# Retuned schedule constants, regrouped output projection, reordered last block of the down product, and a Pool share of the final gain

A Trainium2 kernel in Tile, reviewed for correctness before it was run.

## The reference

~~~python
import math
import jax
import jax.numpy as jnp
from jax import lax
import numpy as np
D_MODEL = 1024
BATCH = 1
SEQ = 1024
DEPTH = 2
ROPE_THETA = 10000.0
NORM_EPS = 1e-6
QBLK = 128
NEG = -1e30
A_HEADS = 6
A_HEAD_DIM = 64
A_CONFIGS = ((128, 1), (512, 4), (2048, 16))
B_HEADS = 6
B_NOPE = 64
B_ROPE = 32
B_V = 64
B_Q_LORA = 384
B_KV_LORA = 128
C_HEADS = 4
C_QK = 32
C_V = 2 * C_QK
C_SUBLN_EPS = 1e-5
A_WIDTH = A_HEADS * A_HEAD_DIM
B_WIDTH = B_HEADS * B_V
C_WIDTH = C_HEADS * C_V
MIX_WIDTH = A_WIDTH + B_WIDTH + C_WIDTH
IN_SPLITS = (A_WIDTH, A_WIDTH, A_WIDTH,
             B_Q_LORA, B_KV_LORA, B_ROPE,
             C_HEADS * 2 * C_QK, C_HEADS * 2 * C_QK, C_WIDTH)
IN_COLS = int(sum(IN_SPLITS))
D_FF = 4 * D_MODEL
kernel_name = "hybrid_dilated_mla_diffattn_block"
def rmsnorm(x, g, eps=NORM_EPS):
    xf = x.astype(jnp.float32)
    y = xf * lax.rsqrt(jnp.mean(xf * xf, axis=-1, keepdims=True) + eps)
    return (y * g.astype(jnp.float32)).astype(x.dtype)
def rope_tables(seq, dim):
    half = dim // 2
    inv = 1.0 / (ROPE_THETA ** (jnp.arange(half, dtype=jnp.float32) / half))
    ang = jnp.arange(seq, dtype=jnp.float32)[:, None] * inv[None, :]
    return jnp.cos(ang), jnp.sin(ang)
def apply_rope(x, cos, sin):
    half = x.shape[-1] // 2
    xf = x.astype(jnp.float32)
    x1, x2 = xf[..., :half], xf[..., half:]
    return jnp.concatenate([x1 * cos - x2 * sin, x1 * sin + x2 * cos], axis=-1).astype(x.dtype)
def to_heads(t, n_heads):
    b, s, _ = t.shape
    return t.reshape(b, s, n_heads, -1).transpose(0, 2, 1, 3)
def from_heads(t):
    b, h, s, d = t.shape
    return t.transpose(0, 2, 1, 3).reshape(b, s, h * d)
def banded_attn(q, k, v, span, scale):
    b, g, n, dh = q.shape
    nb = n // span
    qb = q.reshape(b, g, nb, span, dh)
    kb = k.reshape(b, g, nb, span, dh)
    vb = v.reshape(b, g, nb, span, v.shape[-1])
    def with_prev(t):
        prev = jnp.pad(t[:, :, :-1], ((0, 0), (0, 0), (1, 0), (0, 0), (0, 0)))
        return jnp.concatenate([prev, t], axis=3)
    kk, vv = with_prev(kb), with_prev(vb)
    s = jnp.einsum('bgnqd,bgnkd->bgnqk', qb, kk).astype(jnp.float32) * scale
    qi = jnp.arange(span)[:, None]
    ki = jnp.arange(2 * span)[None, :]
    dist = qi + span - ki
    blk = jnp.arange(nb)[:, None, None]
    valid = (dist >= 0) & (dist <= span) & ((blk > 0) | (ki >= span))
    s = jnp.where(valid, s, NEG)
    lse = jax.nn.logsumexp(s, axis=-1)
    p = jnp.exp(s - lse[..., None])
    out = jnp.einsum('bgnqk,bgnkd->bgnqd', p.astype(v.dtype), vv)
    return out.reshape(b, g, n, -1), lse.reshape(b, g, n)
def dilated_attn(q, k, v, window, dilation, scale):
    b, h, s, dh = q.shape
    span = window // dilation
    unit = dilation * span
    sp = -(-s // unit) * unit
    sub = sp // dilation
    def split(t):
        t = jnp.pad(t, ((0, 0), (0, 0), (0, sp - s), (0, 0)))
        return t.reshape(b, h, sub, dilation, t.shape[-1]).transpose(0, 1, 3, 2, 4).reshape(b, h * dilation, sub, t.shape[-1])
    out, lse = banded_attn(split(q), split(k), split(v), span, scale)
    out = out.reshape(b, h, dilation, sub, -1).transpose(0, 1, 3, 2, 4).reshape(b, h, sp, -1)[:, :, :s]
    lse = lse.reshape(b, h, dilation, sub).transpose(0, 1, 3, 2).reshape(b, h, sp)[:, :, :s]
    return out, lse
def causal_attn(q, k, v, scale, coef):
    b, h, m, s, dq = q.shape
    nb = s // QBLK
    qb = q.reshape(b, h, m, nb, QBLK, dq).transpose(3, 0, 1, 2, 4, 5)
    kpos = jnp.arange(s)
    def one(args):
        qblk, i = args
        sc = jnp.einsum('bhmqd,bhmkd->bhmqk', qblk, k).astype(jnp.float32) * scale
        qpos = i * QBLK + jnp.arange(QBLK)
        sc = jnp.where(kpos[None, :] <= qpos[:, None], sc, NEG)
        p = jnp.einsum('bhmqk,m->bhqk', jax.nn.softmax(sc, axis=-1), coef)
        return jnp.einsum('bhqk,bhkd->bhqd', p.astype(v.dtype), v)
    out = lax.map(one, (qb, jnp.arange(nb)))
    return out.transpose(1, 2, 0, 3, 4).reshape(b, h, s, -1)
def mixer_dilated(qa, ka, va, cos64, sin64):
    q = apply_rope(to_heads(qa, A_HEADS), cos64, sin64)
    k = apply_rope(to_heads(ka, A_HEADS), cos64, sin64)
    v = to_heads(va, A_HEADS)
    scale = A_HEAD_DIM ** -0.5
    outs, lses = [], []
    for window, dilation in A_CONFIGS:
        o, l = dilated_attn(q, k, v, window, dilation, scale)
        outs.append(o)
        lses.append(l)
    w = jax.nn.softmax(jnp.stack(lses, axis=0), axis=0)
    out = jnp.sum(w[..., None].astype(v.dtype) * jnp.stack(outs, axis=0), axis=0)
    return from_heads(out)
def mixer_mla(cq, ckv, kr, q_norm_g, w_uq, kv_norm_g, w_ukv, cos32, sin32):
    b, s, _ = cq.shape
    qf = to_heads(rmsnorm(cq, q_norm_g) @ w_uq, B_HEADS)
    kvf = to_heads(rmsnorm(ckv, kv_norm_g) @ w_ukv, B_HEADS)
    q = jnp.concatenate([qf[..., :B_NOPE], apply_rope(qf[..., B_NOPE:], cos32, sin32)], axis=-1)
    k_rope = jnp.broadcast_to(apply_rope(kr, cos32, sin32)[:, None], (b, B_HEADS, s, B_ROPE))
    k = jnp.concatenate([kvf[..., :B_NOPE], k_rope], axis=-1)
    v = kvf[..., B_NOPE:]
    coef = jnp.ones((1,), jnp.float32)
    out = causal_attn(q[:, :, None], k[:, :, None], v, (B_NOPE + B_ROPE) ** -0.5, coef)
    return from_heads(out)
def mixer_diff(qc, kc, vc, lam_params, subln_g, lam_init, cos32, sin32):
    b, s, _ = qc.shape
    q = apply_rope(qc.reshape(b, s, C_HEADS, 2, C_QK).transpose(0, 2, 3, 1, 4), cos32, sin32)
    k = apply_rope(kc.reshape(b, s, C_HEADS, 2, C_QK).transpose(0, 2, 3, 1, 4), cos32, sin32)
    v = to_heads(vc, C_HEADS)
    lp = lam_params.astype(jnp.float32)
    lam = jnp.exp(jnp.sum(lp[0] * lp[1])) - jnp.exp(jnp.sum(lp[2] * lp[3])) + lam_init
    coef = jnp.stack([jnp.ones((), jnp.float32), -lam])
    out = causal_attn(q, k, v, C_QK ** -0.5, coef)
    out = rmsnorm(out, subln_g, C_SUBLN_EPS) * (1.0 - lam_init)
    return from_heads(out)
def setup_inputs(seed: int = 0) -> dict:
    key = jax.random.key(seed)
    ks = jax.random.split(key, 16)
    def nrm(k, shape, fan):
        return jax.random.normal(k, shape, jnp.float32) * (fan ** -0.5)
    def gain(k, shape):
        return 1.0 + 0.02 * jax.random.normal(k, shape, jnp.float32)
    return {
        "x": jax.random.normal(ks[0], (BATCH, SEQ, D_MODEL), jnp.float32),
        "ln1_g": gain(ks[1], (DEPTH, D_MODEL)),
        "w_in": nrm(ks[2], (DEPTH, D_MODEL, IN_COLS), D_MODEL),
        "mla_q_norm_g": gain(ks[3], (DEPTH, B_Q_LORA)),
        "mla_w_uq": nrm(ks[4], (DEPTH, B_Q_LORA, B_HEADS * (B_NOPE + B_ROPE)), B_Q_LORA),
        "mla_kv_norm_g": gain(ks[5], (DEPTH, B_KV_LORA)),
        "mla_w_ukv": nrm(ks[6], (DEPTH, B_KV_LORA, B_HEADS * (B_NOPE + B_V)), B_KV_LORA),
        "diff_lambda": 0.1 * jax.random.normal(ks[7], (DEPTH, 4, C_QK), jnp.float32),
        "diff_subln_g": gain(ks[8], (DEPTH, C_V)),
        "w_o": nrm(ks[9], (DEPTH, MIX_WIDTH, D_MODEL), MIX_WIDTH),
        "ln2_g": gain(ks[10], (DEPTH, D_MODEL)),
        "w_up": nrm(ks[11], (DEPTH, D_MODEL, D_FF), D_MODEL),
        "w_down": nrm(ks[12], (DEPTH, D_FF, D_MODEL), D_FF),
        "final_g": gain(ks[13], (D_MODEL,)),
    }
def reference(x, ln1_g, w_in, mla_q_norm_g, mla_w_uq, mla_kv_norm_g, mla_w_ukv,
              diff_lambda, diff_subln_g, w_o, ln2_g, w_up, w_down, final_g):
    s = x.shape[1]
    cos64, sin64 = rope_tables(s, A_HEAD_DIM)
    cos32, sin32 = rope_tables(s, C_QK)
    split_idx = [int(v) for v in np.cumsum(IN_SPLITS)[:-1]]
    for layer in range(DEPTH):
        lam_init = 0.8 - 0.6 * math.exp(-0.3 * layer)
        h = rmsnorm(x, ln1_g[layer])
        proj = h @ w_in[layer]
        qa, ka, va, cq, ckv, kr, qc, kc, vc = jnp.split(proj, split_idx, axis=-1)
        out_a = mixer_dilated(qa, ka, va, cos64, sin64)
        out_b = mixer_mla(cq, ckv, kr, mla_q_norm_g[layer], mla_w_uq[layer],
                          mla_kv_norm_g[layer], mla_w_ukv[layer], cos32, sin32)
        out_c = mixer_diff(qc, kc, vc, diff_lambda[layer], diff_subln_g[layer], lam_init, cos32, sin32)
        mixed = jnp.concatenate([out_a, out_b, out_c], axis=-1)
        x = x + mixed @ w_o[layer]
        u = rmsnorm(x, ln2_g[layer]) @ w_up[layer]
        x = x + jnp.square(jax.nn.relu(u)) @ w_down[layer]
    return rmsnorm(x, final_g)
_drawn_inputs = setup_inputs
def setup_inputs(seed=0):
    import zlib
    import numpy as np
    out = dict(_drawn_inputs(seed))
    spreads = {}
    factors = {'ln1_g': 3.273,
     'mla_q_norm_g': 8.0,
     'mla_kv_norm_g': 8.0,
     'diff_subln_g': 5.413,
     'final_g': 2.725}
    for name, (base, spread) in spreads.items():
        noise = np.random.default_rng([zlib.crc32(name.encode()), seed]).standard_normal(out[name].shape)
        drawn = base * np.exp(spread * noise) if base else spread * noise
        out[name] = jnp.asarray(drawn.astype(out[name].dtype))
    for name, factor in factors.items():
        out[name] = (out[name] * factor).astype(out[name].dtype)
    return out
~~~

## The kernel before

This version passed the check below.

Parts that the change does not touch are left out, as marked.

~~~python
import heapq
import math
from contextlib import ExitStack
import numpy as np
import concourse.bass as bass
import concourse.tile as tile
from concourse import mybir
from concourse._compat import with_exitstack
F32 = mybir.dt.float32
F32R = mybir.dt.float32r
I32 = mybir.dt.int32
AF = mybir.ActivationFunctionType
ALU = mybir.AluOpType
AX = mybir.AxisListType
P = 128
S = 1024
D = 1024
NT = 8
DEPTH = 2
DFF = 4096
IN = 2464
QA, KA, VA, CQ, CKV, KR, QC, KC, VC = 0, 384, 768, 1152, 1536, 1664, 1696, 1952, 2208
SC_A = 64 ** -0.5
SC_B = 96 ** -0.5
SC_C = 32 ** -0.5
BIG = 3.0e38
SLOTS = {'ht': (4096, 8), 'hs': (4096, 2), 'qkv': (12288, 2), 'big': (4096, 3), 'mx': (2048, 2), 'w': (2048, 16), 'p2': (2048, 2), 'pw': (4096, 5), 'stk': (4096, 9), 'tmp': (2048, 3), 'pp': (2048, 5), 'oo': (2048, 2), 'ms': (2048, 2)}
BANKS = {'s': 6, 'pt': 3, 'o': 2, 'x': 3, 'c': 6, 'l': 4, 'v': 3, 'f': 5, 'j': 8, 'u': 8, 't': 4, 'd': 8}
RANKS = (0, -10, 0, 0, 100)
LATE = 3700
RU = 'oo'
WB = -140
PG = (0, 3)
CHUNKS = ("A0", "C0", "C1", "A1", "A2")
SHARE = (3.0, 7.5, 7.5, 10.0)
WEIGHT = (0.794, 1.089, 1.186)
SPAN = (0.5, 0.7, 0.2, 0.7, 0.9)
PLAN = ((-1.3, 7), (9.8, 15), (14.3, 22.7), (22.7, 30.5), (31.2, 37.2), (37.5, 38.9), (40, 46.2), (45.5, 54.7), (58, 62.9), (62.3, 66))
LAG = 3
DEEP = 6000.0
WAYS = {'lnorm': 's', 'lend': 'v', 'hi': 'g', 'hiact': 's', 'lo': 'vg', 'lop': 'g', 'evac': 'sv', 'norm': 'g', 'osum': 's', 'oadd': 'g', 'lsc': 'gs', 'rope': 'v', 'sq': 's', 'fadd': 'gv', 'fhi': 'sg', 'flo': 'vg', 'fnorm': 'sg', 'fevac': 'sv', 'fsnap': 's', 'fsq': 'sv'}
SHARED = 0.5
BLOCKS = (0, 4, 8, 12, 15)
ORDER = (6, 5, 7, 4, 3, 1, 2)
MIX = {6: 'ht', 0: 'ht', 7: 'ht', 1: 'ht', 2: 'stk', 3: 'stk', 4: 'hs', 5: 'stk'}
AHEAD = 5
LEAD = 2
EARLY = 3
EARLY_AT = 0
XB = -40
NB = (0, 0)
XR = 1
LN = ((0, 1), (2, 3), (4, 5), (6,), (7,))
HT = ('p2', 'mx', 'oo', 'ms')
DT = (('p2', 'mx', 'oo', 'ms'), ('w',) * 4, ('w',) * 4, ('w',) * 4)
TC_ARGS = dict(schedule_with_timeline_sim=True)
ENGINES = {"tensor": "PE", "vector": "DVE", "scalar": "Activation", "gpsimd": "Pool", "sync": "SP"}
HOP = {"gpsimd": 190.0, "scalar": 200.0, "tensor": 200.0, "vector": 210.0, "sync": 200.0}
HOPS = {("gpsimd", "vector"): 70.0, ("scalar", "gpsimd"): 180.0, ("scalar", "tensor"): 280.0, ("scalar", "vector"): 150.0,
        ("vector", "tensor"): 256.0, ("scalar", "scalar"): 153.0, ("vector", "vector"): 90.0, ("gpsimd", "gpsimd"): 90.0,
        ("tensor", "tensor"): 0.0}
def _shape_of(pattern, shape, sizes):
    def parse(side):
        out, cur = [], None
        for w in side.replace("(", " ( ").replace(")", " ) ").split():
            if w == "(":
                cur = []
            elif w == ")":
                out.append(cur)
                cur = None
            elif cur is not None:
                cur.append(w)
            else:
                out.append([w])
        return out
    left, right = [parse(x) for x in pattern.split("->")]
    n = dict(sizes)
    for grp, d in zip(left, shape):
        known = math.prod(n[w] for w in grp if w in n)
        for w in grp:
            if w not in n:
                n[w] = d // known
    return tuple(math.prod(n[w] for w in grp) for grp in right)
class View:
    def __init__(self, base, shape, chain=(), box=None, dt=None, dims=None):
        self.base, self.shape, self.chain, self.box, self.dt = base, tuple(shape), chain, box, dt
        self.dims = dims
    def __getitem__(self, ix):
        full = ix if isinstance(ix, tuple) else (ix,)
        if Ellipsis in full:
            k = full.index(Ellipsis)
# ... lines 92 to 94 left out
        for ax, (d, i) in enumerate(zip(self.shape, full)):
            lo, hi = i.indices(d)[:2] if isinstance(i, slice) else (i, i + 1)
            if self.dims is not None:
                b, at = self.dims[ax], self.box[self.dims[ax]][0]
                box[b] = (at + lo, at + hi)
            if isinstance(i, slice):
                shape.append(hi - lo)
                dims.append(None if self.dims is None else self.dims[ax])
        return View(self.base, shape, self.chain + (("__getitem__", (ix,), {}),), tuple(box), self.dt, None if self.dims is None else dims)
    def rearrange(self, pattern, **kw):
        return View(self.base, _shape_of(pattern, self.shape, kw), self.chain + (("rearrange", (pattern,), kw),), self.box, self.dt)
    def bitcast(self, dt):
        return View(self.base, self.shape, self.chain + (("bitcast", (dt,), {}),), self.box, dt, self.dims)
    def unsqueeze(self, d):
        return View(self.base, self.shape[:d] + (1,) + self.shape[d:], self.chain + (("unsqueeze", (d,), {}),), self.box, self.dt)
    def broadcast_to(self, shape):
        return View(self.base, shape, self.chain + (("broadcast_to", (shape,), {}),), self.box, self.dt)
    def real(self):
        r = self.base.made
        for f, a, k in self.chain:
            r = getattr(r, f)(*a, **k)
        return r
class Noted:
    def __init__(self, pool, shape, dt, tag, bufs, name, psum):
        self.pool, self.shape, self.dt, self.tag, self.bufs, self.name, self.psum = pool, shape, dt, tag, bufs, name, psum
        self.made, self.acc, self.left, self.end = None, [], 0, 0.0
    def make(self):
        if self.made is None:
            kw = dict(tag=self.tag, bufs=1 if self.psum else self.bufs) if self.tag else {}
            self.made = self.pool.tile(list(self.shape), self.dt, name=self.name, **kw)
class Engine:
    def __init__(self, rec, name):
        self.rec, self.name = rec, name
    def __getattr__(self, method):
        return lambda *a, **k: self.rec.note(self.name, method, a, k)
class Op:
    def __init__(self, ways, costs, one, deps, after, tiles, fresh, rank):
# ... lines 132 to 134 left out
class Recorder:
    def __init__(self, nc):
        self.nc, self.ops, self.bias, self.tags = nc, [], 0, {}
        for e in ENGINES:
            setattr(self, e, Engine(self, e))
    def tile(self, pool, shape, dt, name, tag=None, bufs=1, psum=False):
        return View(Noted(pool, tuple(shape), dt, tag, bufs, name, psum), shape, (), tuple((0, d) for d in shape), dt, list(range(len(shape))))
    def note(self, eng, method, args, kw):
        return self.either((eng, method, args, kw))
    def either(self, *ways):
        eng, method, args, kw = ways[0]
        one = eng if len(ways) == 1 else None
        outs = [kw[k] for k in ("out", "accum_out") if k in kw]
        ins = [v for k, v in kw.items() if k not in ("out", "accum_out")] + list(args[0 if "out" in kw else 1:])
        if "out" not in kw:
            outs.insert(0, args[0])
        i, deps, after, tiles, fresh = len(self.ops), set(), set(), [], []
        for v, wr in [(v, False) for v in ins] + [(v, True) for v in outs]:
            if not isinstance(v, View):
                continue
            t = v.base
            box = None if t.psum and eng == "tensor" and wr else v.box
            box = box or tuple((0, d) for d in t.shape)
            if not t.acc and t.tag and t not in fresh:
                fresh.append(t)
            keep = []
            assert wr or any(w and all(x[0] < y[1] and y[0] < x[1] for x, y in zip(b, box)) for b, j, w in t.acc), t.name
            for b, j, w in t.acc:
                if j != i and t.psum and (one is None or self.ops[j].one != one):
                    deps.add(j)
                if (w or wr) and all(x[0] < y[1] and y[0] < x[1] for x, y in zip(b, box)):
                    if j != i:
                        deps.add(j)
                    if wr and all(y[0] <= x[0] and x[1] <= y[1] for x, y in zip(b, box)):
                        continue
                keep.append((b, j, w))
            if wr or t.name != "ident":
                t.acc = keep + [(box, i, wr)]
            if t not in tiles:
                tiles.append(t)
                t.left += 1
                if t in fresh or not t.tag:
                    t.first = i
                else:
                    after.add(t.first)
        for t in fresh:
            self.tags.setdefault((id(t.pool), t.tag), []).append(t)
        costs = {w[0]: self.cost(*w, ins, outs) for w in ways}
        op = Op({w[0]: w for w in ways}, costs, one, deps, after - deps, tiles, fresh, i + self.bias)
        two = (args[1], args[3]) if method == "scalar_tensor_tensor" else (kw.get("in0"), kw.get("in1"))
        wide = [v for v in two if isinstance(v, View) and not v.base.psum]
        banks = any(isinstance(v, View) and v.base.psum for v in ins + outs)
        op.port["gpsimd"] = 120.0
        if len(wide) > 1 or not banks and method in ("tensor_scalar", "tensor_copy", "tensor_single_scalar"):
            op.port["vector"] = 60.0
        self.ops.append(op)
    @staticmethod
    def cost(eng, method, args, kw, ins, outs):
        n = math.prod(outs[0].shape[1:])
        ptr = any(isinstance(v, View) and math.prod(v.shape[1:]) == 1 for v in ins) and n > 1
        if eng == "tensor":
            return 0.835 * n + 2.7 if method == "transpose" else 0.4297 * n + 6.5
        if eng == "scalar":
            psum = any(isinstance(v, View) and v.base.psum for v in ins)
            return (50 if psum else 92) + 0.835 * n + 93 * ptr + 93 * ("accum_out" in kw)
        if eng == "gpsimd":
            return (150 + 2.15 * n) if method == "tensor_tensor" else (160 + 0.832 * n + 83 * ptr)
        if eng == "vector":
            if method == "tensor_reduce":
                n = math.prod(ins[0].shape[1:])
            return 69 + 1.04 * n + (120 if method == "scalar_tensor_tensor" and n > 8 else 60) * ptr
        return 650.0 if all(isinstance(v, View) and v.base.tag for v in (args[0], args[1])) else 475.0
    def order(self):
        ops = self.ops
# ... lines 209 to 228 left out
        offered = [False] * n
        psums = [k for k, v in self.tags.items() if v[0].psum]
        held = {k: 0 for k in psums}
        banks = {z: 0.0 for z in range(8)}
        def room(t):
            k = (id(t.pool), t.tag)
            if held[k] >= t.bufs:
                return None
            kept = sum(1 for q in psums if q != k and not held[q] and turn[q] < len(self.tags[q]) and self.tags[q][turn[q]].first < t.first)
            return sorted(banks.values())[0] if len(banks) > kept else None
        def heads():
            return [first[self.tags[q][turn[q]]] for q in psums if turn[q] < len(self.tags[q])]
        def offer(i):
# ... lines 242 to 244 left out
            for t in ops[i].fresh:
                k = (id(t.pool), t.tag)
                if self.tags[k][turn[k]] is not t:
                    return
                got = room(t) if t.psum else min(slots[k], default=None)
                if got is None:
                    return
# ... lines 252 to 255 left out
        def top(heap, e):
            while heap and ops[heap[0][1]].way not in (None, e):
                heapq.heappop(heap)
            return heap
# ... lines 260 to 262 left out
        while True:
# ... lines 264 to 332 left out
            for u in users[i]:
                waits[u] -= 1
                at[u] = max(at[u], end + HOPS.get((e, next(iter(ops[u].ways))), HOP[e]))
                if not waits[u]:
                    again.append(u)
            for u in behind[i]:
                waits[u] -= 1
                at[u] = max(at[u], t0)
                if not waits[u]:
                    again.append(u)
            for u in again:
# ... lines 344 to 365 left out
):
    nc = Recorder(tc.nc)
    cp = ctx.enter_context(tc.tile_pool(name="cp", bufs=1))
    pool = ctx.enter_context(tc.tile_pool(name="pool", bufs=1))
    sm = ctx.enter_context(tc.tile_pool(name="sm", bufs=16))
    psum = ctx.enter_context(tc.tile_pool(name="psum", bufs=1, space=bass.MemoryType.PSUM))
    dram = ctx.enter_context(tc.tile_pool(name="dram", bufs=1, space=bass.MemoryType.DRAM))
    def tl(tag, shape, name, dt=F32):
        assert 4 * math.prod(shape[1:]) <= SLOTS[tag][0]
        return nc.tile(pool, shape, dt, name, tag, SLOTS[tag][1])
    def b4(shape, name, dt=F32):
        return tl("big", shape, name, dt)
    def bank(tag, name):
        return nc.tile(psum, [P, 512], F32, name, tag, BANKS[tag], True)
# ... lines 380 to 386 left out
    def st(name, n=16):
        return nc.tile(sm, [P, 16], F32, name, "st", 16)
    def one(shape, name, bufs=2):
        return nc.tile(sm, shape, F32, name, name, bufs)
    LETTER = {"s": "scalar", "v": "vector", "g": "gpsimd"}
    def copy(kind, o, i, scale=None):
# ... lines 393 to 400 left out
        nc.either(*ways)
    def pair(kind, o, a, b, op):
        nc.either(*[(LETTER[z], "tensor_tensor", (), dict(out=o, in0=a, in1=b, op=op)) for z in WAYS[kind]])
    def hi_pool(o, i, scale=None):
# ... lines 405 to 428 left out
    ident = nc.tile(cp, [P, P], F32, "ident")
    nc.sync.dma_start(ident, c_ident)
    xl_dram = nc.tile(dram, [S, D], F32, "xl_dram")
    x_dram = nc.tile(dram, [S, D], F32, "x_dram")
    hc_dram = nc.tile(dram, [7, 16, P, 512], F32, "hc_dram")
    hp_dram = nc.tile(dram, [2 * (16 - BLOCKS[-1]), P, S], F32, "hp_dram")
    hl_dram = nc.tile(dram, [DEPTH * NT, P, D], F32, "hl_dram")
    cq_dram = nc.tile(dram, [DEPTH * S, 512], F32, "cq_dram")
    mix_dram = nc.tile(dram, [DEPTH * D, S], F32, "mix_dram")
# ... lines 438 to 441 left out
    def newton(y, v, w):
# ... lines 443 to 448 left out
        for _ in range(3):
# ... lines 450 to 454 left out
            nc.vector.scalar_tensor_tensor(y, a, 1.5, y, ALU.add, ALU.mult)
    def rope(t3, u, cos, s1, s2, h):
        pair("rope", u[..., 0:h], t3[..., h:], s1, ALU.mult)
        pair("rope", u[..., h:], t3[..., 0:h], s2, ALU.mult)
        pair("rope", t3, t3, cos, ALU.mult)
        pair("rope", t3, t3, u, ALU.add)
    def sumsq(acc, src, nm, n=D, kind="sq"):
        junk = tl("pw" if n > 512 else "ms", [P, n], f"jk_{nm}")
        ways = {"s": ("scalar", "activation", (junk, src, AF.Square), dict(accum_out=acc)),
                "v": ("vector", "tensor_tensor_reduce", (), dict(out=junk, in0=src, in1=src, scale=1.0, scalar=0.0, op0=ALU.mult, op1=ALU.add, accum_out=acc))}
        nc.either(*[ways[z] for z in WAYS[kind]])
    def split(src, nm, scale=None, shape=None):
        shape = shape or [P, 512]
        h = tl("w", shape, f"h_{nm}", F32R)
# ... lines 469 to 475 left out
    for L in range(DEPTH):
# ... lines 477 to 576 left out
        def chunk(ci, bp):
# ... lines 578 to 592 left out
            cur, n = {}, 416 if bp is None else 512
            def part(t, k):
                if k == 0:
                    cur["hl"] = tl("hs", [P, 8, P], f"hs_{L}_{ci}_{t}", F32R)
# ... lines 597 to 667 left out
        def scores(hd, g):
# ... lines 669 to 671 left out
            def piece(i, mi, z, c0, m):
                W = (i + 1) * P
# ... lines 674 to 699 left out
            for i in (2 * g, 2 * g + 1):
                for mi in range(len(maps)):
                    W = (i + 1) * P
# ... lines 703 to 763 left out
        def prep_a(h):
# ... lines 765 to 770 left out
            k2s = tl("stk", [P, S], f"k2s_{nm}", F32R)
            def two(src):
                def f(o, ts_):
                    hi_pool(o[:, :, 0:64], src[:, ts_, c])
# ... lines 775 to 925 left out
        def prep_c(h):
# ... lines 927 to 931 left out
            if par == 0:
                cst[i] = one([P, NT, 2, 2], "tot")
            tot = cst[i]
            sts_ = {w: [tl("stk", [P, S], f"{w}s_{nm}{m}", F32R) for m in range(2)] for w in "qk"}
            maps = [([(sts_["q"][m], sts_["k"][m])], cst["nlam"]) for m in range(2)]
            c = slice(64 * par, 64 * par + 64)
            def two(src):
                def f(o, ts_):
                    o4 = o.rearrange("p t (m z d) -> p t m z d", m=2, z=2)
# ... lines 941 to 945 left out
            def rows(w):
                m0, m1 = sts_[w]
                def f(cs, pt):
                    hi_act(m0[:, cs], pt)
                    if cs.start:
                        move = lambda d, r, s_, q: nc.sync.dma_start(d[r:r + q].bitcast(F32), m0[s_:s_ + q].bitcast(F32))
                        move(m1, 0, 64, 64)
                        if w == "q":
# ... lines 954 to 960 left out
                return f
            k = turned(f"k{nm}", two(kc), rows("k"))
            q = turned(f"q{nm}", two(qc), rows("q"))
            bl = zipped(k[0], k[1], q[0], q[1])
            def fin(g, o):
# ... lines 966 to 970 left out
                box = []
                def norm():
                    pt = bank("c", f"ct_{nm}_{g}")
                    for t in range(4):
                        nc.tensor.transpose(pt[:, t * P:(t + 1) * P], of[:, t * P:(t + 1) * P], ident)
                    sq = tl("ms", [P, 8, 64], f"csq_{nm}_{g}")
                    nc.scalar.activation(sq.rearrange("p a b -> p (a b)"), pt, AF.Square)
                    nc.vector.tensor_reduce(out=r[:, 0:8], in_=sq, axis=AX.X, op=ALU.add)
                    ri = one([P, 8], "ci")
                    nc.vector.reciprocal(ri.rearrange("p (a b) -> p a b", b=2), tot[:, 4 * g:4 * g + 4, 0, :])
                    nc.vector.tensor_tensor(out=r[:, 0:8], in0=r[:, 0:8], in1=ri, op=ALU.mult)
                    nc.vector.tensor_tensor(out=r[:, 0:8], in0=r[:, 0:8], in1=ri, op=ALU.mult)
                    rstd_of(r[:, 8:16], r[:, 0:8], 64, 1e-5, 8, f"c{nm}{g}")
                    nc.vector.tensor_tensor(out=r[:, 8:16], in0=r[:, 8:16], in1=ri, op=ALU.mult)
                    nc.vector.tensor_tensor(out=sq, in0=pt.rearrange("p (a b) -> p a b", b=64),
                                            in1=r[:, 8:16].unsqueeze(2).broadcast_to([P, 8, 64]), op=ALU.mult)
                    box.append(sq)
                def back():
                    sq = box[0]
                    pb = bank("c", f"cb_{nm}_{g}")
                    for t in range(4):
                        nc.tensor.transpose(pb[:, t * P:(t + 1) * P], sq[:, 2 * t:2 * t + 2, :].rearrange("p a b -> p (a b)"), ident)
                    hi_act(of, pb)
                    mix_out(6 + i, g, of)
                later.extend([(SPAN[3], norm), (SPAN[4], back)])
            return bl, dict(P={}, tot=[tot[:, :, m, par:par + 1] for m in range(2)], maps=maps, mask=mask_c, scale=SC_C, nm=nm, v=make_v(vc[:, :, 64 * par:64 * par + 64], par, nm), fin=fin)
        xs = [None] * NT
        groups = [(6, 0), (7, 1), (2, 3, 4), (5,)]
        def project_load(gi):
            ws, mx = [], []
            if gi == 0:
                for t in range(NT):
                    xs[t] = x_tile(t, f"xr_{L}_{t}")
                    src = x[0] if L == 0 else xl_dram
                    nc.sync.dma_start(xs[t], src[t * P:(t + 1) * P, :])
            for f in groups[gi]:
                sc = cst["sg2"] if f >= 6 else None
                ws.append([split(w_o[L, f * P:(f + 1) * P, z * 512:(z + 1) * 512], f"wo_{L}_{f}_{z}", sc) for z in range(2)])
                tag = MIX[f]
                mh = tl(tag, [P, S], f"mixh_{L}_{f}", F32R)
                ml = tl(tag, [P, S], f"mixl_{L}_{f}", F32R)
                for z in range(2):
                    cs = slice(z * 512, (z + 1) * 512)
                    raw = tl("pp", [P, 512], f"mixr_{L}_{f}_{z}")
                    nc.sync.dma_start(raw, mix_dram[L * D + f * P:L * D + (f + 1) * P, cs])
                    hi_pool(mh[:, cs], raw)
                    lo_dve(ml[:, cs], raw, mh[:, cs])
                mx.append((mh, ml))
            return ws, mx
        def project_mm(o, t, c, ws, mx, start, stop):
            ts_ = slice(t * P, (t + 1) * P)
            for fi in range(len(mx)):
                mm3(o, mx[fi][0][:, ts_], mx[fi][1][:, ts_], ws[fi][c][0], ws[fi][c][1], start and fi == 0, stop and fi == len(mx) - 1)
        def project_add(o, t, c):
            cs = slice(c * 512, (c + 1) * 512)
            nc.vector.tensor_tensor(out=xs[t][:, cs], in0=o, in1=xs[t][:, cs], op=ALU.add)
        def project(gi):
            box = []
            def part(t, c):
                o = bank("f", f"po_{L}_{gi}_{t}_{c}")
                project_mm(o, t, c, *box[0], True, True)
                project_add(o, t, c)
            return [(0, lambda: box.append(project_load(gi)))] + [(1296, lambda t=t, c=c: part(t, c)) for t in range(NT) for c in range(2)]
        units = [(prep_a if ci[0] == "A" else prep_c, 2 * int(ci[1]) + j) for ci in CHUNKS for j in range(2)]
        units += [(prep_b, h) for h in range(6)]
        later = []
        def take(bl, part):
            goal = part * sum(c for c, _ in bl) + 1
            out = []
            while bl and goal > 0:
                goal -= bl[0][0]
                out.append(bl.pop(0))
            return out
        def spread(main, extra):
            keyed = []
            for z, (bl, k0, k1) in enumerate(main + extra):
                tot, at = sum(c for c, _ in bl) or 1, 0
                for c, f in bl:
                    keyed.append((k0 + (k1 - k0) * (at + c / 2) / tot, len(keyed), f, min(z, 3)))
                    at += c
            for k, f in later:
                keyed.append((k, len(keyed), f, 4))
            later.clear()
            for _, _, f, kind in sorted(keyed, key=lambda x: x[:2]):
                nc.bias = RANKS[kind]
                f()
            nc.bias = 0
        def last_chunk():
            bl, out = chunk(CHUNKS[4], None), []
            lat = latents()
            out.append(bl.pop(0))
            for t in range(NT):
                out += bl[8 * t:8 * t + 8]
                if t >= LAG:
                    out.append(lat.pop(0))
            return out + lat
        beside = [(make(), s0, s1) for make, (s0, s1) in zip((
            lambda: chunk(CHUNKS[1], 0), lambda: chunk(CHUNKS[2], 1), lambda: chunk(CHUNKS[3], 2), last_chunk,
            shared_b, lambda: pair_b(0), lambda: pair_b(1), lambda: pair_b(2), lambda: project(0), lambda: project(1)), PLAN)]
        def upto(x):
            i = int(x)
            n = lambda j: WEIGHT["ACB".index(units[min(j // 4, 15)][0].__name__[5].upper())] * SHARE[j % 4]
            return sum(n(j) for j in range(i)) + (x - i) * n(i) if x > 0 else x * 10.0
        def aside(x):
# ... lines 1075 to 1084 left out
        for n in range(len(units)):
            for g in range(4):
                bl, pre = scores(hds[n], g), []
                if n + 1 < len(units):
# ... lines 1089 to 1092 left out
                    if g >= first:
                        pre = take(prep, 1 / (4 - g))
                spread([(bl, SPAN[0] if g == 0 else 0, SPAN[1] if g == 3 else 1), (values(*pend) if pend else [], 0, 1), (pre, SPAN[2], 1)], aside(n * 4 + g))
                pend = (hds[n], g)
        spread([(values(*pend), 0, 1)], aside(64))
        spread([], aside(65))
        assert not any(bl for bl, _, _ in beside) and not later
        g2 = cols(ln2_g[L], 8, "g2")
        most, last = project_load(2), project_load(3)
        po_ = {}
        for t in range(4):
# ... lines 1104 to 1119 left out
        XTAG = {1: "ht", 2: "ht", 3: "stk", 5: "stk"}
# ... lines 1121 to 1151 left out
        UT, JUNK = ("hs", "hs", "big", "pw", "pw"), 2
# ... lines 1153 to 1232 left out
        def up_b(p):
# ... lines 1234 to 1241 left out
            up_parts(p, 6, s2)
            pair("fadd", s2, a12, s2, ALU.subtract)
            up_parts(p, 3, s2)
            s3 = up_sum(p, 3, a11, a21, ALU.subtract)
# ... lines 1246 to 1263 left out
            hq = {(0, 0): h11, (0, 1): m1, (1, 0): h12, (1, 1): h22}
            if p >= BLOCKS[-1]:
                for (t, f), v in hq.items():
                    nc.sync.dma_start(hp_dram[2 * (p - BLOCKS[-1]) + f, :, t * 512:(t + 1) * 512], v)
                return
            b11, b12, b21, b22 = h11, m1, h12, h22
# ... lines 1270 to 1274 left out
            keep(4, b22)
            pair("fadd", c1, b21, b22, ALU.add)
            keep(5, c1)
            pair("fadd", c2, c1, b11, ALU.subtract)
            keep(6, c2)
            pair("fadd", c3, b11, b21, ALU.subtract)
            keep(7, c3)
            c4 = tl("pp", [P, 512], f"hc_{L}_{p}_3")
            pair("fadd", c4, b12, c2, ALU.subtract)
            keep(3, c4)
        for p in range(AHEAD):
# ... lines 1286 to 1289 left out
                if z < 16:
                    up_a(z)
        PAT = ("ht",) * 8 + ("pw",) * 5
        seq = [0]
        def two(nm):
            seq[0] += 1
            return tl(PAT[(seq[0] - 1) % len(PAT)], [P, 2, 512], nm, F32R)
        acc = {i: [tl("stk", [P, 2, 512], f"acc_{L}_{i}_{h}") for h in range(2)] for i in (6, 5, 1)}
        first, dn_w = True, {}
        def dn_load(p):
            for f in range(2):
                for z in range(2):
                    q = tl(DT[p % len(DT)][2 * f + z], [P, 512], f"wd_{L}_{p}_{f}_{z}")
                    r = (2 * p + f) * P
                    nc.sync.dma_start(q, w_down[L, r:r + P, z * 512:(z + 1) * 512])
                    dn_w[p, f, z] = q
        TT = ("stk", "stk", "stk", "hs")
        for b0, b1 in zip(BLOCKS, BLOCKS[1:]):
            dn_t = {}
            for p in range(b0, b1):
                dn_load(p)
            for i in ORDER:
                if first and i == ORDER[XR]:
                    xs = [None] * NT
                    for t in range(NT):
                        xs[t] = x_tile(t, f"xd_{L}_{t}")
                        nc.sync.dma_start(xs[t], x_dram[t * P:(t + 1) * P, :])
                ab = []
                for p in range(b0, b1):
                    raw = tl(HT[p % 4] if first and i == ORDER[0] else "pp", [P, 512], f"hr_{L}_{p}_{i}")
                    nc.sync.dma_start(raw, hc_dram[i - 1, p])
                    a, b = two(f"ha_{L}_{p}_{i}"), two(f"hb_{L}_{p}_{i}")
                    hi_lo(a[:, 0], a[:, 1], raw)
                    b11, b12, b21, b22 = [dn_w[p, f, z] for f in range(2) for z in range(2)]
                    if i == 6:
                        dn_t[p] = tl(TT[p - b0], [P, 2, 512], f"wt_{L}_{p}")
                    if i in (4, 5, 6, 7):
                        t3, t2 = dn_t[p][:, 0], dn_t[p][:, 1]
                    if i == 6:
                        pair("fadd", t3, b22, b12, ALU.subtract)
                        pair("fadd", t2, t3, b11, ALU.add)
                    if i == 4:
                        pair("fadd", t2, b21, t2, ALU.subtract)
                    t1 = None
                    if i == 5:
                        t1 = tl("tmp", [P, 512], f"wt1_{L}_{p}")
                        pair("fadd", t1, b12, b11, ALU.subtract)
                    hi_lo(b[:, 0], b[:, 1], {1: b11, 2: b21, 3: b22, 5: t1}[i] if i in (1, 2, 3, 5) else t3 if i == 7 else t2)
                    ab.append((a, b))
                for t in range(4):
                    if i in (6, 5, 1):
                        o = bank("d", f"pd_{L}_{b0}_{i}_{t}")
                        if i == 6 and t == 0:
                            pd_ = {}
                    else:
                        o = pd_[{7: 6, 4: 6, 3: 5, 2: 1}[i], t]
                    if i in (6, 5, 1):
                        pd_[i, t] = o
                    ts_ = slice(t * P, (t + 1) * P)
                    for n, (a, b) in enumerate(ab):
                        mm3(o, a[:, 0, ts_], a[:, 1, ts_], b[:, 0], b[:, 1], n == 0 and i in (6, 5, 1), n == len(ab) - 1)
                    if i in (6, 5, 1):
                        to = acc[i][t // 2][:, t % 2]
                    else:
                        to = {7: xs[t + 4][:, 512:], 4: xs[t + 4][:, 0:512], 3: xs[t][:, 512:], 2: xs[t][:, 0:512]}[i]
                    if first and i in (6, 5, 1):
                        copy("fsnap", to, o)
                    else:
                        plus(to, o, to)
                    if b1 == BLOCKS[-1] and i == 1:
                        a6, a5, a1 = [acc[z][t // 2][:, t % 2] for z in (6, 5, 1)]
                        pair("fadd", xs[t + 4][:, 0:512], xs[t + 4][:, 0:512], a1, ALU.add)
                        pair("fadd", a5, a5, a1, ALU.add)
                        pair("fadd", xs[t + 4][:, 512:], xs[t + 4][:, 512:], a5, ALU.add)
                        pair("fadd", a1, a1, a6, ALU.add)
                        pair("fadd", xs[t][:, 512:], xs[t][:, 512:], a1, ALU.add)
            first = False
        ys = {}
        def last_sum(t, w, z):
            if z == 0:
                ys[w] = st(f"fsq_{t}")
            junk = tl("pw", [P, D], f"jk_f{t}")
            nc.scalar.activation(junk, xs[t], AF.Square, accum_out=ys[w][:, z:z + 1])
            ys[t, 0] = tl("ht", [P, D], f"y_{t}")
            for c in range(2):
                cs = slice(c * 512, (c + 1) * 512)
                nc.vector.tensor_tensor(out=ys[t, 0][:, cs], in0=xs[t][:, cs], in1=gf[:, cs], op=ALU.mult)
        def last_norm(ts):
            sq, n = ys[ts], len(ts)
            rstd_of(sq[:, 2:2 + n], sq[:, 0:n], D, 1e-6, n, f"fin{ts[0]}")
            for z, t in enumerate(ts):
                for c in range(2):
                    cs = slice(c * 512, (c + 1) * 512)
                    copy("lnorm" if t < 6 or c == 0 else "lend", ys[t, 0][:, cs], ys[t, 0][:, cs], sq[:, 2 + z:3 + z])
                    nc.sync.dma_start(out[0, t * P:(t + 1) * P, cs], ys[t, 0][:, cs])
        if L == DEPTH - 1:
            gf = tl("hs", [P, D], "gf")
            nc.sync.dma_start(gf, bcast_row(final_g, D))
        hp, wp = [], []
        for f in range(2 * BLOCKS[-1], 32):
            a, b = two(f"hpa_{L}_{f}"), two(f"hpb_{L}_{f}")
            a, b = [v.rearrange("p a b -> p (a b)") for v in (a, b)]
            for z in range(2):
                cs = slice(z * 512, (z + 1) * 512)
                raw = tl("pp", [P, 512], f"hpr_{L}_{f}_{z}")
                nc.sync.dma_start(raw, hp_dram[f - 2 * BLOCKS[-1], :, cs])
                copy("fhi", a[:, cs], raw)
                pair("flo", b[:, cs], raw, a[:, cs].bitcast(F32), ALU.subtract)
            hp.append((a, b))
            wp.append([split(w_down[L, f * P:(f + 1) * P, z * 512:(z + 1) * 512], f"wd_{L}_{f}_{z}") for z in range(2)])
        for t in range(NT):
            ts_ = slice(t * P, (t + 1) * P)
            for z in range(2):
                o = bank("d", f"pdl_{L}_{t}_{z}")
                cs = slice(z * 512, (z + 1) * 512)
                for f in range(len(hp)):
                    mm3(o, hp[f][0][:, ts_], hp[f][1][:, ts_], wp[f][z][0], wp[f][z][1], f == 0, f == len(hp) - 1)
                nc.vector.tensor_tensor(out=xs[t][:, cs], in0=o, in1=xs[t][:, cs], op=ALU.add)
            if L == DEPTH - 1:
                ts = next(g for g in LN if t in g)
                last_sum(t, ts, ts.index(t))
                if t == ts[-1]:
# ... lines 1412 to 1415 left out
_INS = ["x", "ln1_g", "w_in", "mla_q_norm_g", "mla_w_uq", "mla_kv_norm_g", "mla_w_ukv", "diff_lambda",
        "diff_subln_g", "w_o", "ln2_g", "w_up", "w_down", "final_g"]
_OUTS = [((1, S, D), "float32")]
def _constants():
# ... lines 1420 to 1426 left out
    q = np.arange(P)[:, None, None]
    b = np.arange(NT)[None, :, None]
    k = np.arange(P)[None, None, :]
    dist = (NT - 1 - b) * P + q - k
    mult = (dist <= 128).astype(np.int64) + ((dist % 4 == 0) & (dist <= 512)) + (dist % 16 == 0)
    mult = np.where(dist >= 0, mult, 0)
# ... lines 1433 to 1436 left out
def kernel(**inputs):
# ... lines 1438 to 1442 left out
    nc = _bacc.Bacc("TRN2", target_bir_lowering=False, num_devices=1)
    arrays, args = {}, []
    given = [(n, _np.ascontiguousarray(inputs[n])) for n in _INS]
    given += [(f"const{i}", c) for i, c in enumerate(_constants())]
    for name, a in given:
        arrays[f"in_{name}_dram"] = a
        args.append(nc.dram_tensor(f"in_{name}_dram", a.shape, _mybir.dt.from_np(a.dtype), kind="ExternalInput").ap())
    for i, (shape, dtype) in enumerate(_OUTS):
        dt = _mybir.dt.from_np(_np.dtype(dtype))
        args.append(nc.dram_tensor(f"out_{i}_dram", shape, dt, kind="ExternalOutput").ap())
# ... lines 1453 to 1458 left out
~~~

## The change

The change shortens the tail of each layer. The last block of the Winograd-style down projection runs its seven products in its own order (`LORDER`). The closing sums of the saved products are spread over that block, each issued as soon as its product arrives. The first output-projection pass takes four row groups for one column half at a time, which halves the evacuations and adds. The ordering model's port costs, biases and plan are refitted, and part of the final gain multiply moves to Pool.

~~~diff
--- before.py
+++ after.py
@@ -25,33 +25,36 @@
 SC_C = 32 ** -0.5
 BIG = 3.0e38
 SLOTS = {'ht': (4096, 8), 'hs': (4096, 2), 'qkv': (12288, 2), 'big': (4096, 3), 'mx': (2048, 2), 'w': (2048, 16), 'p2': (2048, 2), 'pw': (4096, 5), 'stk': (4096, 9), 'tmp': (2048, 3), 'pp': (2048, 5), 'oo': (2048, 2), 'ms': (2048, 2)}
 BANKS = {'s': 6, 'pt': 3, 'o': 2, 'x': 3, 'c': 6, 'l': 4, 'v': 3, 'f': 5, 'j': 8, 'u': 8, 't': 4, 'd': 8}
-RANKS = (0, -10, 0, 0, 100)
-LATE = 3700
+RANKS = (-6, -10, -7, 0, 163)
+LATE = 3785
 RU = 'oo'
-WB = -140
+WB = -141
 PG = (0, 3)
 CHUNKS = ("A0", "C0", "C1", "A1", "A2")
-SHARE = (3.0, 7.5, 7.5, 10.0)
-WEIGHT = (0.794, 1.089, 1.186)
-SPAN = (0.5, 0.7, 0.2, 0.7, 0.9)
-PLAN = ((-1.3, 7), (9.8, 15), (14.3, 22.7), (22.7, 30.5), (31.2, 37.2), (37.5, 38.9), (40, 46.2), (45.5, 54.7), (58, 62.9), (62.3, 66))
+SHARE = (3.0, 7.5, 7.5, 9.65)
+WEIGHT = (0.758, 1.061, 1.301)
+SPAN = (0.46, 0.65, 0.32, 0.73, 0.84)
+PLAN = ((-1.1, 6.5), (9.8, 15), (14.3, 22.7), (22.7, 30.5), (31.1, 37.2), (37.5, 39.2), (40, 46.2), (45.5, 54.1), (58, 62.7), (61.2, 66))
 LAG = 3
 DEEP = 6000.0
-WAYS = {'lnorm': 's', 'lend': 'v', 'hi': 'g', 'hiact': 's', 'lo': 'vg', 'lop': 'g', 'evac': 'sv', 'norm': 'g', 'osum': 's', 'oadd': 'g', 'lsc': 'gs', 'rope': 'v', 'sq': 's', 'fadd': 'gv', 'fhi': 'sg', 'flo': 'vg', 'fnorm': 'sg', 'fevac': 'sv', 'fsnap': 's', 'fsq': 'sv'}
+WAYS = {'lgain': 'g', 'lnorm': 's', 'lend': 'v', 'hi': 'g', 'hiact': 's', 'lo': 'vg', 'lop': 'g', 'evac': 'sv', 'norm': 'g', 'osum': 's', 'oadd': 'g', 'lsc': 'gs', 'rope': 'v', 'sq': 's', 'fadd': 'gv', 'fhi': 'sg', 'flo': 'vg', 'fnorm': 'sg', 'fevac': 'sv', 'fsnap': 's', 'fsq': 'sv'}
 SHARED = 0.5
 BLOCKS = (0, 4, 8, 12, 15)
+LORDER = (1, 2, 6, 7, 4, 5, 3)
+LSUM = 6
 ORDER = (6, 5, 7, 4, 3, 1, 2)
 MIX = {6: 'ht', 0: 'ht', 7: 'ht', 1: 'ht', 2: 'stk', 3: 'stk', 4: 'hs', 5: 'stk'}
 AHEAD = 5
 LEAD = 2
 EARLY = 3
 EARLY_AT = 0
-XB = -40
-NB = (0, 0)
+XB = 192
+NB = (-121, 4)
 XR = 1
-LN = ((0, 1), (2, 3), (4, 5), (6,), (7,))
+LG = (0, 1)
+LN = ((0, 1), (2, 3), (4, 5), (6, 7))
 HT = ('p2', 'mx', 'oo', 'ms')
 DT = (('p2', 'mx', 'oo', 'ms'), ('w',) * 4, ('w',) * 4, ('w',) * 4)
 TC_ARGS = dict(schedule_with_timeline_sim=True)
 ENGINES = {"tensor": "PE", "vector": "DVE", "scalar": "Activation", "gpsimd": "Pool", "sync": "SP"}
@@ -180,10 +183,9 @@
         for t in fresh:
             self.tags.setdefault((id(t.pool), t.tag), []).append(t)
         costs = {w[0]: self.cost(*w, ins, outs) for w in ways}
         op = Op({w[0]: w for w in ways}, costs, one, deps, after - deps, tiles, fresh, i + self.bias)
-        two = (args[1], args[3]) if method == "scalar_tensor_tensor" else (kw.get("in0"), kw.get("in1"))
-        wide = [v for v in two if isinstance(v, View) and not v.base.psum]
+        wide = [v for v in ins if isinstance(v, View) and not v.base.psum and math.prod(v.shape[1:]) > 1]
         banks = any(isinstance(v, View) and v.base.psum for v in ins + outs)
         op.port["gpsimd"] = 120.0
         if len(wide) > 1 or not banks and method in ("tensor_scalar", "tensor_copy", "tensor_single_scalar"):
             op.port["vector"] = 60.0
@@ -994,19 +996,22 @@
                     mix_out(6 + i, g, of)
                 later.extend([(SPAN[3], norm), (SPAN[4], back)])
             return bl, dict(P={}, tot=[tot[:, :, m, par:par + 1] for m in range(2)], maps=maps, mask=mask_c, scale=SC_C, nm=nm, v=make_v(vc[:, :, 64 * par:64 * par + 64], par, nm), fin=fin)
         xs = [None] * NT
-        groups = [(6, 0), (7, 1), (2, 3, 4), (5,)]
+        groups = [(6, 0, 7, 1), (6, 0, 7, 1), (2, 3, 4), (5,)]
+        early = []
         def project_load(gi):
-            ws, mx = [], []
+            ws, mx = [], early if gi < 2 else []
             if gi == 0:
                 for t in range(NT):
                     xs[t] = x_tile(t, f"xr_{L}_{t}")
                     src = x[0] if L == 0 else xl_dram
                     nc.sync.dma_start(xs[t], src[t * P:(t + 1) * P, :])
             for f in groups[gi]:
                 sc = cst["sg2"] if f >= 6 else None
-                ws.append([split(w_o[L, f * P:(f + 1) * P, z * 512:(z + 1) * 512], f"wo_{L}_{f}_{z}", sc) for z in range(2)])
+                ws.append([split(w_o[L, f * P:(f + 1) * P, z * 512:(z + 1) * 512], f"wo_{L}_{f}_{z}", sc) if gi in (z, 2, 3) else None for z in range(2)])
+                if gi == 1:
+                    continue
                 tag = MIX[f]
                 mh = tl(tag, [P, S], f"mixh_{L}_{f}", F32R)
                 ml = tl(tag, [P, S], f"mixl_{L}_{f}", F32R)
                 for z in range(2):
@@ -1029,9 +1034,9 @@
             def part(t, c):
                 o = bank("f", f"po_{L}_{gi}_{t}_{c}")
                 project_mm(o, t, c, *box[0], True, True)
                 project_add(o, t, c)
-            return [(0, lambda: box.append(project_load(gi)))] + [(1296, lambda t=t, c=c: part(t, c)) for t in range(NT) for c in range(2)]
+            return [(0, lambda: box.append(project_load(gi)))] + [(2724, lambda t=t: part(t, gi)) for t in range(NT)]
         units = [(prep_a if ci[0] == "A" else prep_c, 2 * int(ci[1]) + j) for ci in CHUNKS for j in range(2)]
         units += [(prep_b, h) for h in range(6)]
         later = []
         def take(bl, part):
@@ -1307,9 +1312,9 @@
         for b0, b1 in zip(BLOCKS, BLOCKS[1:]):
             dn_t = {}
             for p in range(b0, b1):
                 dn_load(p)
-            for i in ORDER:
+            for i in ORDER if b1 != BLOCKS[-1] else LORDER:
                 if first and i == ORDER[XR]:
                     xs = [None] * NT
                     for t in range(NT):
                         xs[t] = x_tile(t, f"xd_{L}_{t}")
@@ -1355,15 +1360,18 @@
                     if first and i in (6, 5, 1):
                         copy("fsnap", to, o)
                     else:
                         plus(to, o, to)
-                    if b1 == BLOCKS[-1] and i == 1:
+                    if b1 == BLOCKS[-1] and i in (1, 5, 6):
                         a6, a5, a1 = [acc[z][t // 2][:, t % 2] for z in (6, 5, 1)]
-                        pair("fadd", xs[t + 4][:, 0:512], xs[t + 4][:, 0:512], a1, ALU.add)
-                        pair("fadd", a5, a5, a1, ALU.add)
-                        pair("fadd", xs[t + 4][:, 512:], xs[t + 4][:, 512:], a5, ALU.add)
-                        pair("fadd", a1, a1, a6, ALU.add)
-                        pair("fadd", xs[t][:, 512:], xs[t][:, 512:], a1, ALU.add)
+                        if i == 1:
+                            pair("fadd", xs[t + 4][:, 0:512], xs[t + 4][:, 0:512], a1, ALU.add)
+                        if i == LORDER[-2]:
+                            pair("fadd", a5, a5, a1, ALU.add)
+                            pair("fadd", xs[t + 4][:, 512:], xs[t + 4][:, 512:], a5, ALU.add)
+                        if i == LSUM:
+                            pair("fadd", a1, a1, a6, ALU.add)
+                            pair("fadd", xs[t][:, 512:], xs[t][:, 512:], a1, ALU.add)
             first = False
         ys = {}
         def last_sum(t, w, z):
             if z == 0:
@@ -1372,9 +1380,9 @@
             nc.scalar.activation(junk, xs[t], AF.Square, accum_out=ys[w][:, z:z + 1])
             ys[t, 0] = tl("ht", [P, D], f"y_{t}")
             for c in range(2):
                 cs = slice(c * 512, (c + 1) * 512)
-                nc.vector.tensor_tensor(out=ys[t, 0][:, cs], in0=xs[t][:, cs], in1=gf[:, cs], op=ALU.mult)
+                pair("lgain" if t in LG else "lend", ys[t, 0][:, cs], xs[t][:, cs], gf[:, cs], ALU.mult)
         def last_norm(ts):
             sq, n = ys[ts], len(ts)
             rstd_of(sq[:, 2:2 + n], sq[:, 0:n], D, 1e-6, n, f"fin{ts[0]}")
             for z, t in enumerate(ts):
~~~

## The check

The check is the build for the chip, then a run in the instruction-level simulator with its race detector on. The run must end, and the outputs must be finite and agree with the reference within bounds. The ways it can end:

A. it passes
B. a data race: two accesses to the same memory (SBUF, PSUM or DRAM) that nothing orders, a PSUM bank conflict among them
C. a semaphore race: a wait that different increments can meet, or an increment or clear that is not ordered with a wait and can change what the wait sees
D. deadlock or hang: instructions wait on each other for ever, whether the build finds the cycle, the simulator stops, or the run times out
E. NaN or inf turns up in an output or on the way
F. wrong values: finite, but they differ from the reference by more than the check allows
G. a read of memory that was never written or still holds another tile's data, or an access out of bounds
H. the build refuses the kernel: no space, an operand or instruction that the hardware rules do not allow, or a check of the builder such as low-precision accumulation
I. the chip stops the program with an error

## The review, before the run

**Closing sums of the down product (least trust).** The operands fix the algebra:
- `keep(5, c1)` holds H21+H22, `keep(6, c2)` subtracts H11, and `keep(7, c3)` is H11−H21.
- `t3 = b22 - b12`, `t2 = t3 + b11`, and product 4 uses `b21 - t2`.

This is Winograd's scheme:
- C11 = P1+P2
- C21 = P1+P6+P7+P4
- C22 = P1+P6+P7+P5
- C12 = P1+P6+P5+P3

Products 7 and 4 take `o = pd_[{7: 6, 4: 6, 3: 5, 2: 1}[i], t]`. Their start flag is `n == 0 and i in (6, 5, 1)`, so it is false and they add onto P6 in the bank. The Trainium skill's page "PSUM — Partial Sum Buffer" says a matmul without the first flag accumulates where an earlier one wrote. The evacuation of 7 therefore adds P6+P7 to `xs[t + 4][:, 512:]`. That quarter still needs exactly P1+P5.

The old tail ran `a5 += a1`, added `a5` to C22, and only then ran `a1 += a6`. The new tail hangs these steps on `i`, with `LORDER = (1, 2, 6, 7, 4, 5, 3)` and `LSUM = 6`. For each t:
- i=1: C21 += a1, where a1 = P1. Correct.
- i=6 (`i == LSUM`): `a1 += a6`, so a1 = P1+P6. Then C12 += a1. Correct, since P5+P3 arrives at i=3.
- i=5 (`i == LORDER[-2]`): `a5 += a1` reads the overwritten a1, so a5 = P5+P1+P6. Then C22 += a5.

C22 ends as P1+2·P6+P7+P5. The recorder orders these accesses faithfully in program order, so the result is deterministic and raises no race.

The extra term is P6 summed over blocks 0 to 14. For roughly unit `u`, squared relu gives H a mean of 0.5 and a variance of about 1.25. S2 then has a mean square near 4. T2 has variance about 3/4096, and the inner length is 15·128 = 1920. The extra standard deviation is near 2.4, as large as the residual itself. It covers rows 512 to 1023, columns 512 to 1023, in both layers. Layer 0's error then reaches all columns of those rows through layer 1. The final rmsnorm does not remove it.

**Other effects of `LORDER`.**
- `dn_t` is made at i=6, before 7, 4 and 5 use it; `t2` is rewritten at 4 after 6 has read it. Safe.
- `pd_ = {}` fires at i=6, after 1 and 2 have used the older dictionary. Nothing later asks for key 1. Safe.
- Bank pool `d` of 8 holds four banks for product 1, then four for 6, then four for 5. Earlier ones are released in time.
- `stk`: six accumulators plus three `dn_t` tiles make nine. Fits.

**Projection.**
- `early` is created inside the layer loop. `project_load(0)` fills it with four pairs and `project_load(1)` reuses them.
- `gi in (z, 2, 3)` leaves `None` only in the column half that `part(t, gi)` never indexes.
- The eight mix tiles take all eight `ht` slots until pass 1 ends. Groups 2 and 3 use `stk` and `hs`, so they do not compete. Other users lie in omitted lines, which leaves a small deadlock chance.
- Weights use 4·1·2 = 8 `w` tiles per pass, as before. The loads at 58 and 61.2 keep pass 0's load first.
- Rows 6, 0, 7 and 1 of `mix_dram` come from units 0 to 7, long finished by then.

**Final norm.** Group `(6, 7)` uses the same two-column path as the other pairs. `lgain` on Pool touches only SBUF. The keys of `ys` do not collide.

**Port model and constants.** `wide` changes the modelled port cost, and through it possibly order and engine choice. Biases alter order, not recorded dependencies. An ordering stall cannot be fully excluded.

Chances: A 4%, B 1%, C 1%, D 3%, E 1%, F 87%, G 1%, H 2%, I 0%.

Forecast: F

## The result

The version gave wrong values.

~~~text
output 0 (1, 1024, 1024): relative error 4.736e-01 (under 2e-2 is asked for); farthest at (0, 961, 1016): -3.876059055328369 for 6.78358793258667
~~~

## Why

**The fault.** Products 6, 5 and 1 of the down projection are kept in SBUF accumulators (a6, a5, a1), and the closing sums overwrite a5 and a1 in place. The change lets one overwrite happen before the last read of the old value.

The operands fix what each quarter of the result must be. Write Pn for product n:
- rows 0–511, columns 0–511: P1+P2
- rows 0–511, columns 512–1023: P1+P6+P5+P3
- rows 512–1023, columns 0–511: P1+P6+P7+P4
- rows 512–1023, columns 512–1023: P1+P6+P7+P5

Products 7, 4, 3 and 2 continue in the PSUM bank of 6, 6, 5 and 1, by `o = pd_[{7: 6, 4: 6, 3: 5, 2: 1}[i], t]`. So `xs[t + 4][:, 512:]` receives P6+P7 at i=7 and still needs P1+P5.

**Before the change**, all sums ran at i=1, which was last but one in `ORDER`. For each t, `a5` took a1 while it still held P1. After that `pair("fadd", a1, a1, a6, ALU.add)` made a1 into P1+P6 for the upper right quarter.

**After the change**, the last block walks `LORDER = (1, 2, 6, 7, 4, 5, 3)` with `LSUM = 6`. For each t:
1. At i=1, a1 = P1 is added to the lower left quarter. This is right.
2. At i=6, `if i == LSUM:` makes a1 = P1+P6 and adds it to the upper right quarter. This is right.
3. At i=5, `if i == LORDER[-2]:` runs `pair("fadd", a5, a5, a1, ALU.add)`. It now gives P5+P1+P6, which goes into `xs[t + 4][:, 512:]`.

The lower right quarter ends as P1+2·P6+P7+P5. The surplus is P6 summed over p = 0 to 14, in each layer.

The textual order inside the `if` body still puts the a5 step first. That no longer matters, because the two steps run on different trips of the `i` loop.

**The message.** The farthest element is (0, 961, 1016). Since 961 // 128 = 7, the row lies in `xs[7]`, which is `xs[t + 4]` with t = 3. Column 1016 lies in `512:`. This is inside the quarter that takes the surplus. The values are finite, and the relative error is 4.736e-01 against 2e-2. The accesses are ordered as written, so the race detector has nothing to report.

**Repair.** No repair is shown. The smallest is `LSUM = 5` (not run). The a1 step then falls on the same trip as the a5 step and after it in the text, as before the change, and a6 is already complete. This cures the arithmetic, at the price of a later add into the upper right quarter.

A second repair keeps the early add (not run). At `LSUM`, write the sum into a6 with `pair("fadd", a6, a6, a1, ALU.add)` and add a6 to `xs[t][:, 512:]`. Then a1 stays P1. Nothing reads a6 afterwards, because products 7 and 4 continue from the PSUM bank.

By reading, the rest of the diff does not enter this sum: the regrouped projection, `lgain`, the `wide` port model, the biases and `PLAN`.

**Not settled.** No error per quarter or per layer is printed, and no run isolates the other edits. A smaller second fault is therefore not excluded. How the relative error is defined is not shown either, so 4.736e-01 is not derived exactly.

## On a chip

Yes, it would do the same harm on a chip: the instructions ask for the wrong sum, so a correctly ordered run returns finite wrong values with no error raised. This rests on the kernel's code alone; no chip run is shown.

## The review in hindsight

The review named both the fault and the outcome. The deciding step was to write each quarter as a sum of products and then follow the content of `a1` trip by trip through `LORDER`: "`a5 += a1` reads the overwritten a1, so a5 = P5+P1+P6."

It did not stop at the unchanged textual order of the lines in the `if` body. It asked on which trip each line runs.

It also predicted the region, "rows 512 to 1023, columns 512 to 1023", and the farthest element (961, 1016) lies there. Its size estimate for the surplus, a standard deviation near 2.4, made a pass within the bound very unlikely.

Its remark that the accesses are ordered and so raise no race correctly separated F from B. No real flaw shows against the result. The findings on the projection and the bank pools were not tested separately by this run.

## What to carry to other kernels

When in-place sums are moved onto different trips of a loop, write down what each accumulator holds after every trip, in the new order, and compare each output's total with the old one. Lines that keep their textual order can still swap in execution when each gets its own loop condition. A value overwritten too early in a well-ordered program raises no race; in this run the comparison with the reference caught it.
